# A change to a kernel

A Trainium2 kernel in raw Bass. Each change is traced through the code before it is run; then its result is given, and at the end why.

## The inputs

From the reference program:

~~~python
D_MODEL = 1024
BATCH = 1
SEQ = 512
DEPTH = 1
CONV_CH = D_MODEL
CONV_K = 31
HEAD_DIM = 128
N_HEADS = D_MODEL // HEAD_DIM
DELTA_W = N_HEADS * HEAD_DIM
SHORT_CONV = 5
N_DIR = 2
CHUNK = 64
D_FF = -(-8 * D_MODEL // (3 * 256)) * 256
PLE_DIM = 256
NORM_EPS = 1e-6
LN_EPS = 1e-5
IN_SIZES = (CONV_CH, CONV_CH, DELTA_W, DELTA_W, DELTA_W, DELTA_W,
            N_DIR * N_HEADS, N_DIR * N_HEADS, D_MODEL, D_MODEL)
IN_TOTAL = sum(IN_SIZES)
POOL_WINDOWS = (2, 4, 8, 16)
POOL_WIDTH = D_MODEL // 2
POOL_GROUP = POOL_WIDTH // len(POOL_WINDOWS)
HEAD_DIM_2 = 64
N_HEADS_2 = (D_MODEL // 2) // HEAD_DIM_2
N_KV_HEADS = 2
ATTN_WIDTH = N_HEADS_2 * HEAD_DIM_2
KV_WIDTH = N_KV_HEADS * HEAD_DIM_2
WINDOW = 128
BLOCK = 128
ROPE_THETA = 500000.0
ROT_DIM = HEAD_DIM_2 // 4
MIX_WIDTH = POOL_WIDTH + ATTN_WIDTH
IN_WIDTH = POOL_WIDTH + ATTN_WIDTH + 2 * KV_WIDTH
D_FF_2 = 2816
EPS = 1e-6
NEG_INF = -1e30
_drawn_inputs = setup_inputs
def setup_inputs(seed=0):
    out = dict(first_inputs(seed))
    for name, value in second_inputs(seed + 1).items():
        if name != "x":
            out[name + "_2"] = value
    return out
def setup_inputs(seed=0):
    import zlib
    import numpy as np
    out = dict(_drawn_inputs(seed))
    spreads = {}
    factors = {'conv_dw_b': 5.456,
     'conv_ln_b': 8.0,
     'delta_norm_g': 3.019,
     'g_pl': 5.85,
     'sinks_2': 5.755,
     'ffn2_post_2': 3.535}
    for name, (base, spread) in spreads.items():
        noise = np.random.default_rng([zlib.crc32(name.encode()), seed]).standard_normal(out[name].shape)
        drawn = base * np.exp(spread * noise) if base else spread * noise
        out[name] = __import__('jax').numpy.asarray(drawn.astype(out[name].dtype))
    for name, factor in factors.items():
        out[name] = (out[name] * factor).astype(out[name].dtype)
    return out
~~~

## The kernel

This version passes the check below. Parts that the changes do not touch are left out, as marked.

~~~python
import numpy as np
import concourse.bass as bass
from concourse import mybir
from contextlib import ExitStack
F32 = mybir.dt.float32
F32R = mybir.dt.float32r
ALU = mybir.AluOpType
ACT = mybir.ActivationFunctionType
P = 128
T = 512
D = 1024
KT = D // P
FT = 2816 // P
KH = FT // 2
H = 8
HH = 4
NC = T // P
# ... lines 18 to 37 left out
def constant_table():
# ... lines 39 to 45 left out
    for lv in range(LEVELS):
        s = 1 << lv
        same = row // (2 * s) == col // (2 * s)
        low = same & (row // s % 2 == 1) & (col // s % 2 == 0)
        up = same & (row // s % 2 == 0) & (col // s % 2 == 1)
        at = C_LVL + lv * 2 * W64
# ... lines 52 to 68 left out
        self.src, self.cols, self.at = [], [], {}
    def add(self, name, src, cols):
        self.at[name] = len(self.src)
        self.src.append(src)
        self.cols.append(cols)
class Outs:
    def __init__(self):
        self.reader, self.at = [], {}
    def add(self, name, reader):
        self.at[name] = len(self.reader)
        self.reader.append(reader)
    def count(self, o):
        return self.reader[:o + 1].count(self.reader[o])
def build(nc, a, out):
    ctx = ExitStack()
    with ctx:
        sems = {}
        def S(name):
            if name not in sems:
                sems[name] = ctx.enter_context(nc.semaphore(name))
            return sems[name]
# ... lines 90 to 92 left out
        def at(name, cols, dtype=F32, offset=None, shape=None):
# ... lines 94 to 103 left out
        a_hi = at("a_hi", KT * T, F32R, shape=[P, KT, T])
        a_lo = at("a_lo", KT * T, F32R, shape=[P, KT, T])
        X_OFF = base[0]
# ... lines 107 to 110 left out
        gate_p = at("gate_p", 59)
        eps_t = gate_p[:, 33:37]
        tmp1 = at("tmp1", T)
        tmp2 = at("tmp2", T)
        sq = at("sq", 2 * T, shape=[P, 2, T])
        acc = at("acc", T)
        rstd = at("rstd", T)
        nst = at("nst", 16, shape=[P, 2, 8])
        ost = at("ost", 8 * NC, shape=[P, 8 * NC])
        R_OFF = base[0]
        ident = consts[:, C_ID:C_ID + P]
        ones = consts[:, C_ONE:C_ONE + P]
        tri = [consts[:, C_TRI + d * P:C_TRI + (d + 1) * P] for d in range(2)]
        id64 = consts[:, C_I64:C_I64 + W64]
        def v(name, t):
            return vec[:, t, VEC.index(name):VEC.index(name) + 1]
# ... lines 127 to 134 left out
        oT = at("oT", KT * T, offset=X_OFF, shape=[P, KT, T])
        gat = at("gat", 6 * 64, shape=[P, 6, NC, 16])
        D_OFF = base[0]
        J = 2 * HH
# ... lines 139 to 193 left out
        pB = ctx.enter_context(nc.psum_tensor("pB", [P, J, P], F32))
        pC = ctx.enter_context(nc.psum_tensor("pC", [P, J, P], F32))
        c0 = pC[:, 0:HH, :].rearrange("p (j a) b -> p (j a b)", a=1).rearrange("p (j c) -> p j c", c=W64)
# ... lines 197 to 202 stand in the diff
        spill_z = nc.dram_tensor("spill_z", [H, P, T], F32, kind="Internal").ap()
        spill_p = nc.dram_tensor("spill_p", [KT, P, T], F32, kind="Internal").ap()
        U = Units()
# ... lines 206 to 239 left out
        for key in MIX:
# ... lines 241 to 245 left out
        O = Outs()
        AUX = {}
        def aux(key, reader):
            O.add(key, reader)
            AUX[key] = len(AUX)
        for t in range(KT):
            O.add(("pl", t), "A")
        for t in range(KT):
# ... lines 254 to 277 stand in the diff
            O.add(("wo", i), "D")
        def ffn_outs(f):
            for m in range(FT):
                O.add(("fg" + f, m), "D")
                O.add(("fu" + f, m), "D")
# ... lines 283 to 298 left out
        for i, key in enumerate(MFILL):
# ... lines 300 to 315 left out
        UNIT = 3 * KT
        assert sum(GAP) == 4 * UNIT and taps_unit * (KT - 2) + 4 * sum(TAP) >= len(TAPS)
        def cslot(t):
            return cacc[:, t, :] if t < 2 else cpad[:, t - 2, 0:T]
        def csum_in(t):
            return oT[:, KT - 1] if t == KT - 1 else cslot(t)
        def wait(eng, name, value):
            if not isinstance(value, int) or value > 0:
                eng.wait_ge(S(name), value)
        def ev_wait(eng, key):
            o = O.at[key]
            eng.wait_ge(S("ev" + O.reader[o]), O.count(o))
        def unit_out(eng, key, n=None):
            eng.wait_ge(S("gemm"), (U.at[key] if n is None else n) + 1)
        def aux_out(eng, key):
# ... lines 331 to 336 stand in the diff
        pb2 = pB[:, :, :].rearrange("p (b h k) c -> p b h k c", b=2, h=2)
# ... lines 338 to 340 left out
        def filler(R):
            name, i = (("gate", 4 * R) if R < 4 else ("z", 4 * (R - 4)) if R < 6 else ("co", 4 * (R - 6)))
# ... lines 343 to 352 left out
        tmps = (tmp1, tmp2)
        SETS = ["h", "conv", "o", "ffn0", "pg", "ffn1", "mix", "out", "ffn2"]
        def set_count(s, t):
            return SETS.index(s) * KT + t + 1
        block = ctx.enter_context(nc.Block())
        @block.sync
        def _(sp):
# ... lines 360 to 364 left out
            def side(t, src, ready):
                sp.wait_ge(S(ready[0]), ready[1])
                sp.dma_start(tmps[t % 2][:], src).then_inc(S(f"side{t % 2}"), 16)
            def ev(key):
                return ("ev" + O.reader[O.at[key]], O.count(O.at[key]))
            sp.dma_start(praw[:], a["p"]).then_inc(S("in_p"), 16)
            load(0)
            sp.dma_start(xin[:], a["x"]).then_inc(S("in_x"), 16)
            sp.dma_start(consts[:], a["consts"]).then_inc(S("in_c"), 16)
            sp.dma_start(vec[:], a["vec"]).then_inc(S("in_v"), 16)
            load(1)
            sp.dma_start(swt[:], a["swt"]).then_inc(S("in_s"), 16)
            sp.dma_start(gate_p[:], a["gate_p"]).then_inc(S("in_g"), 16)
            for n in range(2, U.at[("fg0", 0)] + 4):
# ... lines 379 to 388 stand in the diff
                            sp.wait_ge(S("o_acc"), 8)
                        else:
                            sp.wait_ge(S("yv"), t - 1)
                        sp.dma_start(gst[:, t % 2], spill_g[KT + t]).then_inc(S(f"sgb{t % 2}"), 16)
# ... lines 393 to 395 left out
                if n == U.at[("glb", 5)]:
                    sp.wait_ge(S("plf"), KT)
                    sp.dma_start(spill_p.rearrange("t p n -> p t n"), ptile[:]).then_inc(S("spp"), 16)
# ... lines 399 to 421 left out
        def _(pe):
            def begin(key):
                o = O.at[key]
                if o >= 2:
                    q = o - 2
                    pe.wait_ge(S("ev" + O.reader[q]), O.count(q))
                return pg[:, o % 2, :]
# ... lines 429 to 438 left out
            def fresh(s):
                return ("a_lo", set_count(s, 0))
# ... lines 441 to 444 left out
            def unit(key, act=None, part=None, ready=None):
                n = U.at[key]
                if part is None or part[0] == 0:
                    pe.wait_ge(S("w_lo"), n + 1)
                    begin(key)
                ins = products(n, act or act_a(), KT, bank(key), w_tile, part, ready=ready)
                if part is None or part[1] == UNIT:
                    ins.then_inc(S("gemm"), 1)
            def column_sums(key, src, lhs=ones):
                pe.matmul(begin(key), lhs, src, start=True, stop=True).then_inc(S("aux"), 1)
            def token_sums(dst, srcs):
                for c in range(NC):
                    for q, src in enumerate(srcs):
                        ins = pe.matmul(dst[:, c:c + 1], src[:, c * P:(c + 1) * P], ones[:, 0:1], start=q == 0,
                                        stop=q == len(srcs) - 1)
                return ins
            def spread(dst, factors):
                for c in range(NC):
                    ins = pe.matmul(dst[:, c * P:(c + 1) * P], factors[:, c:c + 1].to_broadcast([P, P]), ident,
                                    start=True, stop=True)
                return ins
# ... lines 466 to 495 left out
            for c in range(NC):
                tok = slice(c * P, (c + 1) * P)
                for k in range(KT):
                    for p_, (b, w) in enumerate(((a_hi, w_hi), (a_lo, w_hi), (a_hi, w_lo))):
                        ins = pe.matmul(dst[:, c * 32:(c + 1) * 32], b[:, k, tok],
# ... lines 501 to 512 stand in the diff
                    pe.wait_ge(S("s_upd"), NC - 1)
                for hh in range(HH + 1):
# ... lines 515 to 520 stand in the diff
                            ins = token_sums(nb[:, NC * i:NC * i + NC], (sq[:, i, :],))
                        ins.then_inc(S("l2s"), 1)
                    if hh < HH:
                        unit(("qkv", 3 * h + 1))
                    if hh:
                        pe.wait_ge(S("l2i"), h)
# ... lines 527 to 534 stand in the diff
                        for c in range(NC):
                            ins = pe.transpose(trb[:, 0, c * P:(c + 1) * P], kT[:, hh - 1, c * P:(c + 1) * P], ident)
                        ins.then_inc(S("trp"), 1)
                        pe.wait_ge(S("silu"), 3 * h)
                        for c in range(NC):
                            ins = pe.transpose(trb[:, 1, c * P:(c + 1) * P],
                                               sacc[:, (h - 1) % 2, 2, c * P:(c + 1) * P], ident)
# ... lines 542 to 548 stand in the diff
                    return pe.transpose(dst, src, id64[s, :])
# ... lines 550 to 558 left out
            def delta(R):
                half, r = divmod(R, NC)
                prob = [(j, j // HH, j % HH, chunk(j // HH, r)) for j in range(J)]
                wait(pe, "g_all", 1)
                wait(pe, "o_acc", R)
                if r == 0:
                    pe.wait_ge(S("trc"), 2 * HH * (half + 1))
                for j, d, hh, c in prob:
                    g_col = gat[:, 0, c, d * 8 + HH * half + hh:d * 8 + HH * half + hh + 1]
                    ins = pe.matmul(pA[:, j, :], g_col.to_broadcast([P, P]), tri[d], start=True, stop=True)
                ins.then_inc(S("grow"), 1)
                for j, d, hh, c in prob:
                    tok = slice(c * P, (c + 1) * P)
                    ins = pe.matmul(pB[:, j, :], kT[:, hh, tok], kT[:, hh, tok], start=True, stop=True)
# ... lines 573 to 643 left out
            qkv(0)
# ... lines 645 to 667 stand in the diff
            def ffn(f, nu, s):
                def step(i):
                    for j in range(4):
# ... lines 671 to 675 left out
                        else:
                            o = O.at[(nm, 2 + j // 2)]
                            pe.wait_ge(S("evD"), O.count(o - 2) - 4 + 4 * i)
# ... lines 679 to 683 left out
                        products(U.at[(nm, j // 2)], act_a(), KT, dst, w_tile,
                                 (NORM_AT, UNIT) if first and j == 1 else None,
                                 ready=fresh(s) if first and j == 0 else None).then_inc(S("gemm"), 1)
# ... lines 687 to 790 left out
        def _(act):
# ... lines 792 to 810 left out
            def root(nu):
                act.wait_ge(S("nsum"), nu + 1)
                act.activation(nst[:, 0, 0:NC], nb[:, 0:NC], ACT.Sqrt, scale=1.0 / (P * NORMS[nu]),
                               bias=eps_t[:, 0:1]).then_inc(S("root"), 1)
            def high_o(h):
                act.wait_ge(S("on_z"), h + 1)
                act.activation(a_hi[:, h], oT[:, h], ACT.Copy).then_inc(S("a_hi"), 1)
# ... lines 818 to 837 left out
            for t in range(KT):
                after(("glb", t))
                if t >= 2:
                    ev_wait(act, ("gla", t - 2))
                act.activation(tmps[t % 2][:], bank(("glb", t)), ACT.Sigmoid).then_inc(S("evA"), 1)
# ... lines 843 to 847 left out
            act.activation(gat[:, 5, 0, :], gate_p[:, 0:16], ACT.Exp).then_inc(S("gA"), 1)
            act.wait_ge(S("gD"), 1)
            act.activation(gat[:, 2], gat[:, 3], ACT.Exp).then_inc(S("gA"), 1)
            act.wait_ge(S("gA"), 2)
            act.activation(gat[:, 4], gat[:, 2], ACT.Ln, bias=1.0).then_inc(S("gA"), 1)
            ev_wait(act, ("ab",))
            act.activation(gat[:, 1], gat[:, 1], ACT.Sigmoid).then_inc(S("gA"), 1)
            aux_out(act, ("gc",))
            b = bank(("gc",))
            act.activation(gat[:, 2], quad(b[:, 0:64], NC), ACT.Copy).then_inc(S("gA"), 1)
            act.activation(gat[:, 4], quad(b[:, 64:128], NC), ACT.Copy).then_inc(S("evA"), 1)
            act.wait_ge(S("gA"), 5)
            act.activation(gat[:, 3], gat[:, 2], ACT.Exp).then_inc(S("gA"), 1)
            ev_wait(act, ("gc",))
            act.activation(gat[:, 5], gat[:, 4], ACT.Exp).then_inc(S("gA"), 1)
            act.wait_ge(S("gD"), 3)
            act.activation(gat[:, 4], gat[:, 4], ACT.Exp).then_inc(S("g_all"), 1)
            def qkv(half):
                def padded(h, i):
                    key = ("qkv", 3 * h + i)
                    unit_out(act, key)
                    if h == 0 and i == 0:
                        act.wait_ge(S("a_lo"), KT)
                        act.wait_ge(S("spp"), 16)
                    wait(act, "stap", SK * (3 * (h - 1) + i + 1))
                    act.activation(pad[:, i, SP_:SP_ + T], bank(key), ACT.Copy).then_inc(S("evA"), 1)
                    after(key)
                def silu(h, i):
                    act.wait_ge(S("stap"), SK * (3 * h + i + 1))
                    y = sacc[:, h % 2, i]
                    act.activation(y, y, ACT.Silu).then_inc(S("silu"), 1)
                    if i < 2:
# ... lines 880 to 885 stand in the diff
                        if hh == 0 and half:
# ... lines 887 to 892 stand in the diff
                        for i, s in enumerate((float(P), 1.0)):
# ... lines 894 to 901 stand in the diff
                    if hh:
                        if half and hh == 1:
# ... lines 904 to 906 left out
                        for i, dst in enumerate((ktok, vtok)):
# ... lines 908 to 926 stand in the diff
            def delta(R):
                half, r = divmod(R, NC)
                act.wait_ge(S("pre"), 3 * R + 1)
                wait(act, "o", R)
                act.activation(qd[:], pA[:], ACT.Exp).then_inc(S("eg"), 1)
                act.wait_ge(S("pre"), 3 * R + 2)
                act.activation(en[:], en[:], ACT.Exp, scale=-1.0).then_inc(S("en"), 1)
                act.wait_ge(S("pre"), 3 * R + 3)
                act.activation(et[:], et[:], ACT.Exp).then_inc(S("et"), 1)
                act.wait_ge(S("L"), R + 1)
                wait(act, "ls", LEVELS * R)
                act.activation(lc[lo], en[lo, :, lo], ACT.Copy)
                act.activation(lc[hi_], en[hi_, :, hi_], ACT.Copy).then_inc(S("lc"), 1)
                gap(R, 0)
                gap(R, 1)
                for lv in range(1, LEVELS):
                    act.wait_ge(S("y"), LEVELS * R + lv + 1)
                    act.activation(yb[:], c0, ACT.Copy).then_inc(S("ycp"), 1)
                    gap(R, 2 * lv)
                    gap(R, 2 * lv + 1)
                act.wait_ge(S("yf"), R + 1)
                act.activation(yb[lo, 0:HH], c0[lo, 0:HH], ACT.Copy)
                act.activation(yb[hi_, HH:J], c0[hi_, HH:J], ACT.Copy).then_inc(S("ycp"), 1)
                gap(R, 12)
                gap(R, 13)
                act.wait_ge(S("wt"), R + 1)
                act.activation(kb[:, 0:HH], pA[:, 0:HH], ACT.Copy, scale=-1.0)
                act.activation(kb[:, HH:J], pA[:, HH:J], ACT.Copy, scale=-1.0).then_inc(S("wtcp"), 1)
                gap(R, 14)
                gap(R, 15)
                act.wait_ge(S("vn"), R + 1)
                act.activation(bv[:, 0:HH], pB[:, 0:HH], ACT.Copy)
                act.activation(bv[:, HH:J], pB[:, HH:J], ACT.Copy).then_inc(S("vcp"), 1)
                gap(R, 16)
                gap(R, 17)
            qkv(0)
# ... lines 963 to 997 stand in the diff
                act.wait_ge(S("yv"), t + 1)
                act.activation(yb_hi[:, t], ya[:, t], ACT.Copy).then_inc(S("yb_hi"), 1)
            def xset(s, t, g, nu):
                act.activation(a_hi[:, t], x[:, t], ACT.Copy, scale=v(g, t)).then_inc(S("a_hi"), 1)
                square(nu, t, x[:, t])
            for t in range(KT):
                after(("wo", t))
                ev_wait(act, ("wo", t))
# ... lines 1006 to 1125 left out
        def _(dve):
# ... lines 1127 to 1139 left out
                dve.tensor_copy(rstd[:], nb).then_inc(S("rstd"), 1)
                dve.wait_ge(S("rstd"), nu + 1)
            def low(s, t, src, scale=None):
                dve.wait_ge(S("a_hi"), set_count(s, t))
                if scale is None:
                    ins = dve.tensor_tensor(a_lo[:, t], src, a_hi[:, t].bitcast(F32), ALU.subtract)
                else:
                    ins = dve.scalar_tensor_tensor(a_lo[:, t], src, scale, a_hi[:, t].bitcast(F32),
                                                   ALU.mult, ALU.subtract)
                ins.then_inc(S("a_lo"), 1)
# ... lines 1150 to 1190 left out
                dve.tensor_tensor(cpad[:, t, CP:CP + T], bank(("gla", t)), tmps[t % 2][:], ALU.mult)\
# ... lines 1192 to 1206 left out
            dve.tensor_tensor(gat[:, 2], ab[:, :, 0:16], dt, ALU.add).then_inc(S("gd"), 1)
            dve.tensor_copy(gat[:, 1], ab[:, :, 16:32]).then_inc(S("evD"), 1)
            dve.wait_ge(S("gd"), 1)
            dve.scalar_tensor_tensor(gat[:, 3], gat[:, 2], -1.0, gat[:, 2], ALU.mult, ALU.min).then_inc(S("gd"), 1)
            dve.wait_ge(S("gd"), 2)
            dve.tensor_scalar(gat[:, 0], gat[:, 2], 0.0, None, ALU.max).then_inc(S("gD"), 1)
            dve.wait_ge(S("gD"), 1)
            dve.wait_ge(S("gA"), 3)
            dve.tensor_tensor(gat[:, 0], gat[:, 0], gat[:, 4], ALU.add).then_inc(S("gD"), 1)
            dve.wait_ge(S("gD"), 2)
            ea = gat[:, 5, 0, :].unsqueeze(1).to_broadcast([P, NC, 16])
            dve.scalar_tensor_tensor(gat[:, 0], gat[:, 0], -1.0, ea, ALU.mult, ALU.mult).then_inc(S("g_raw"), 1)
# ... lines 1219 to 1224 stand in the diff
                    ev_wait(dve, ("qkv", n))
                    if h == 0 and i == 0:
# ... lines 1227 to 1229 left out
                    if i < 2:
                        wait(dve, "qk_fin", 2 * (h - 2) + i + 1)
                    else:
                        wait(dve, "trp", 2 * (h - 1))
# ... lines 1234 to 1241 left out
                for hh in range(HH + 1):
                    h = HH * half + hh
                    if hh < HH:
                        after(("qkv", 3 * h))
                        if hh == 0 and half:
                            dve.wait_ge(S("o"), 4)
                            dve.memset(pad[:, :, 0:SP_], 0.0)
                            dve.memset(pad[:, :, SP_ + T:], 0.0).then_inc(S("pzero"), 1)
                            dve.wait_ge(S("pzero"), 2)
                        short_taps(h, 0)
# ... lines 1252 to 1257 stand in the diff
                        for i, dst in enumerate((qT, kT)):
                            dve.wait_ge(S("l2f"), 2 * (h - 1) + i + 1)
                            if half and hh == 1:
                                dve.wait_ge(S("qdm"), 4)
                            dve.tensor_tensor(dst[:, hh - 1], sacc[:, (h - 1) % 2, i], l2b[:, i], ALU.mult)\
                                .then_inc(S("qk_fin"), 1)
                    if hh < HH:
# ... lines 1265 to 1280 stand in the diff
            def delta(R):
                half, r = divmod(R, NC)
                def scal(k, j):
                    d, hh = divmod(j, HH)
                    q = d * 8 + HH * half + hh
                    return gat[:, k, chunk(d, r), q:q + 1]
                dve.wait_ge(S("grow"), R + 1)
                if r == 0:
                    dve.wait_ge(S("g_all"), 1)
                    dve.wait_ge(S("trc"), 2 * HH * (half + 1))
                wait(dve, "o", R)
                for d in range(2):
                    sl, q = slice(d * HH, d * HH + HH), d * 8 + HH * half
                    ins = dve.tensor_tensor(et[:, sl], pA[:, sl], gat[:, 2, chunk(d, r), q:q + HH].unsqueeze(2)
                                            .to_broadcast([P, HH, P]), ALU.subtract)
                ins.then_inc(S("pre"), 1)
                dve.wait_ge(S("pre"), 3 * R + 1)
                wait(dve, "vn", R)
# ... lines 1299 to 1304 stand in the diff
                    ins = dve.scalar_tensor_tensor(en[:, j], pB[:, j], scal(1, j), en[:, j], ALU.mult, ALU.mult)
                ins.then_inc(S("L"), 1)
# ... lines 1307 to 1312 left out
                dve.tensor_tensor(ub[:], i64, c0, ALU.subtract).then_inc(S("u_upd"), 1)
# ... lines 1314 to 1367 left out
            for R in range(4):
# ... lines 1369 to 1401 stand in the diff
                dve.wait_ge(S(f"sgb{t % 2}"), 16 * (t // 2 + 1))
                dve.tensor_tensor(gst[:, t % 2], bank(("do", t)), gst[:, t % 2], ALU.mult).then_inc(S("evD"), 1)
                ev_wait(dve, ("do", t))
                dve.tensor_tensor(ya[:, t], ya[:, t], gst[:, t % 2], ALU.add).then_inc(S("yv"), 1)
                dve.wait_ge(S("yb_hi"), t + 1)
                dve.tensor_tensor(yb_lo[:, t], ya[:, t], yb_hi[:, t].bitcast(F32), ALU.subtract)\
                    .then_inc(S("yb_lo"), 1)
# ... lines 1409 to 1415 stand in the diff
                def step(i):
                    for q in range(2):
                        n = U.at[("fg" + f, q)]
                        du = O.at[("fu" + f, q)]
# ... lines 1420 to 1428 left out
                        dve.tensor_tensor(tmp1[:], bg, rstd[:], ALU.mult).then_inc(S("evD"), 1)
# ... lines 1430 to 1433 left out
                        dve.tensor_tensor(tmp2[:], bu, rstd[:], ALU.mult).then_inc(S("evD"), 1)
# ... lines 1435 to 1529 left out
                dve.tensor_tensor(dst, bank(key), rstd[:], ALU.mult).then_inc(S("evD"), 1)
# ... lines 1531 to 1545 left out
            def bias(s):
# ... lines 1547 to 1560 left out
                dve.tensor_tensor(sml[:, 3, s], sml[:, 1, s], nsink[:, i], ALU.subtract).then_inc(S("bias"), 1)
# ... lines 1562 to 1612 left out
        def _(pool):
# ... lines 1614 to 1617 left out
                    pool.tensor_tensor(acc[:], acc[:], sq[:, t % 2, :], ALU.add).then_inc(S("add"), 1)
            def delta(R):
                half, r = divmod(R, NC)
# ... lines 1621 to 1674 left out
            for R in range(4):
                if R == 0:
                    pool.wait_ge(S("g_all"), 1)
# ... lines 1678 to 1681 left out
            for t in range(1, KT):
                wait(pool, "csum", t - 1)
                pool.tensor_tensor(acc[:], cslot(0) if t == 1 else acc[:], csum_in(t), ALU.add)\
                    .then_inc(S("csum"), 1)
# ... lines 1686 to 1692 stand in the diff
                adds(nu)
            pool.wait_ge(S("uzero"), 1)
            for g in reversed(range(PT_)):
                ev_wait(pool, ("mu", g))
                wait(pool, "wd", PT_ - 1 - g)
# ... lines 1698 to 1709 left out
def kernel(**inputs):
# ... lines 1711 to 1739 left out
    w2, half = f["w_in_2"][0], D // 2
# ... lines 1741 to 1771 left out
~~~

## The check

Each version is built for the chip and then run in the instruction-level simulator with its race detector on. The run must end, and the outputs must be finite and agree with the reference within bounds. A version can fail by a data race, a semaphore race, a deadlock, NaN or inf, wrong values, a read of memory that it has not written, or a refusal by the build. The simulator fills memory that was never written with NaN and refuses most reads of bytes that still belong to an earlier tile.

## Change 1, to the kernel above

~~~diff
--- before.py
+++ after.py
@@ -197,6 +197,7 @@
         ctr = pB[:, 0:HH, :].rearrange("p (j a) b -> p (j a b)", a=1).rearrange("p (j c) -> p j c", c=W64)
         l2b = pC[:, :, :].rearrange("p (b k) c -> p b (k c)", b=2)
         trb = pA[:, :, :].rearrange("p (b k) c -> p b (k c)", b=2)
+        nb2 = pB[:, 0:HH, :].rearrange("p j c -> p (j c)")
         nb = pB[:, HH:J, :].rearrange("p j c -> p (j c)")
         c1 = pC[:, HH:J, :].rearrange("p (j a) b -> p (j a b)", a=1).rearrange("p (j c) -> p j c", c=W64)
         spill_g = nc.dram_tensor("spill_g", [16, P, T], F32, kind="Internal").ap()
@@ -254,24 +255,23 @@
             O.add(("glb", t), "A")
             O.add(("gla", t), "D")
         O.add(("ab",), "D")
-        aux(("gc",), "A")
         def qkv_outs(half):
             for q in range(3 * HH):
                 O.add(("qkv", 3 * HH * half + q), "A")
+                if q == half == 0:
+                    aux(("gc",), "A")
+                if half and q == 6:
+                    aux(("mean",), "A")
+            if half:
+                aux(("var",), "A")
         qkv_outs(0)
         for i in range(16):
             O.add(("gate", i), "A")
         qkv_outs(1)
-        aux(("mean",), "A")
-        for i in range(4):
-            O.add(("z", i), "A")
-        aux(("var",), "A")
-        for i in range(4, 8):
+        for i in range(8):
             O.add(("z", i), "A")
         for i in range(8):
             O.add(("co", i), "D")
-        for h in range(H):
-            aux(("on", h), "D")
         for i in range(8):
             O.add(("do", i), "D")
         for i in range(8):
@@ -331,6 +331,8 @@
             eng.wait_ge(S("aux"), AUX[key] + 1)
         def bank(key):
             return pg[:, O.at[key] % 2, :]
+        def onb(h):
+            return (trb, l2b)[h // 2 % 2][:, h % 2]
         def quad(ap, n=HH):
             return ap.rearrange("p (n c) -> p n c", n=n)
         pa2 = pA[:, :, :].rearrange("p (b h k) c -> p b h (k c)", b=2, h=2)
@@ -379,10 +381,10 @@
                 for t in range(KT):
                     if n == U.at[("co", max(t - 1, 0))] + 4:
                         if t < 2:
-                            sp.wait_ge(S(f"spill{t}"), 16 * 12)
-                        side(t, spill_g[t], ("spill1", 16 * 12) if t < 2 else ev(("co", t - 2)))
-                    if n == U.at[("do", 0)] + 4:
-                        side(t, spill_z[t], ev(("co", 6 + t)) if t < 2 else ("on_z", t - 1))
+                            sp.wait_ge(S(f"spill{t}"), 16 * 10)
+                        side(t, spill_g[t], ("spill1", 16 * 10) if t < 2 else ev(("co", t - 2)))
+                    if n == U.at[("do", 0)] + 4 and t >= HH:
+                        side(t, spill_z[t], ev(("co", 2 + t)) if t < 6 else ("on_z", t - 1))
                     if n == U.at[("do", max(t - 1, 0))] + 4:
                         if t < 2:
                             sp.wait_ge(S("s_upd"), 6)
@@ -501,12 +503,18 @@
                                         w[:, n % 2, k * 32:(k + 1) * 32],
                                         start=k == 0 and p_ == 0, stop=k == KT - 1 and p_ == 2)
             ins.then_inc(S("gemm"), 1)
-            pe.wait_ge(S("g_raw"), 1)
-            dst = begin(("gc",))
-            for d in range(2):
-                pe.matmul(quad(dst[:, 0:64], NC)[:, :, d * 8:d * 8 + 8], tri[d], gat[:, 0, :, d * 8:d * 8 + 8],
-                          start=True, stop=True)
-            pe.matmul(quad(dst[:, 64:128], NC), ones, gat[:, 0], start=True, stop=True).then_inc(S("aux"), 1)
+            def decay_sums():
+                pe.wait_ge(S("g_raw"), 1)
+                dst = begin(("gc",))
+                for d in range(2):
+                    pe.matmul(quad(dst[:, 0:64], NC)[:, :, d * 8:d * 8 + 8], tri[d], gat[:, 0, :, d * 8:d * 8 + 8],
+                              start=True, stop=True)
+                pe.matmul(quad(dst[:, 64:128], NC), ones, gat[:, 0], start=True, stop=True).then_inc(S("aux"), 1)
+            def output_sums(h0, h1):
+                for h in range(h0, h1):
+                    pe.wait_ge(S("onsq"), h + 1)
+                    b, c = (nb2, tmps) if h < HH else (nb, (sq[:, 0, :], sq[:, 1, :]))
+                    token_sums(b[:, NC * (h % HH):NC * (h % HH) + NC], (c[h % 2],)).then_inc(S("ons"), 1)
             def qkv(half):
                 if half:
                     pe.wait_ge(S("o_acc"), NC)
@@ -515,6 +523,14 @@
                     h = HH * half + hh
                     if hh < HH:
                         unit(("qkv", 3 * h))
+                    if h == 0:
+                        decay_sums()
+                    if half and hh == 2:
+                        pe.wait_ge(S("csum"), KT - 1)
+                        column_sums(("mean",), acc[:])
+                    if half and hh == HH:
+                        pe.wait_ge(S("cva"), KT - 1)
+                        column_sums(("var",), rstd[:])
                     if hh:
                         pe.wait_ge(S("l2sq"), 2 * h)
                         for i in range(2):
@@ -527,8 +543,16 @@
                         wait(pe, "qk_fin", 2 * (h - 1))
                         for i in range(2):
                             spread(l2b[:, i], nst[:, 1, NC * i:NC * i + NC]).then_inc(S("l2f"), 1)
+                    if half and hh == 0:
+                        output_sums(0, 2)
                     if hh < HH:
                         unit(("qkv", 3 * h + 2))
+                    if half and hh == 0:
+                        output_sums(2, HH)
+                    if half and hh:
+                        pe.wait_ge(S("on_r"), 1)
+                        wait(pe, "on_g", hh - 1)
+                        spread(nb2, ost[:, NC * (hh - 1):NC * hh]).then_inc(S("onf"), 1)
                     if hh:
                         pe.wait_ge(S("qk_fin"), 2 * h)
                         wait(pe, "trc", 2 * (h - 1))
@@ -542,7 +566,7 @@
                         ins.then_inc(S("trp"), 1)
             def gap(R, g):
                 for key, q, e in parts(R, g):
-                    unit(key, part=(q, e))
+                    unit(key, part=(q, e), ready=fresh("conv") if key == ("co", 0) else None)
             halves = (slice(0, W64), slice(W64, P))
             def turned(dst, src, s):
                 if s == halves[0]:
@@ -645,23 +669,18 @@
             for R in range(4):
                 delta(R)
             qkv(1)
-            pe.wait_ge(S("csum"), KT - 1)
-            column_sums(("mean",), acc[:])
-            delta(4)
-            pe.wait_ge(S("cva"), KT - 1)
-            column_sums(("var",), rstd[:])
-            delta(5)
-            pe.wait_ge(S("a_lo"), set_count("conv", KT - 1))
-            delta(6)
-            delta(7)
-            for h in range(H):
-                pe.wait_ge(S("onsq"), h + 1)
-                token_sums(nb[:, NC * h:NC * h + NC], (sq[:, h % 2, :],)).then_inc(S("ons"), 1)
-            pe.wait_ge(S("on_r"), 1)
-            for h in range(H):
-                spread(begin(("on", h)), ost[:, NC * h:NC * h + NC]).then_inc(S("aux"), 1)
-            for t in range(KT):
-                unit(("do", t), ready=None if t else fresh("o"))
+            for R in range(4, 8):
+                delta(R)
+            output_sums(HH, H)
+            for t in range(2):
+                unit(("do", t), part=(0, UNIT // 2), ready=fresh("o"))
+            pe.wait_ge(S("on_r"), 2)
+            for h in range(HH, H):
+                spread(onb(h), ost[:, NC * h:NC * h + NC]).then_inc(S("onf"), 1)
+            for t in range(2):
+                unit(("do", t), part=(UNIT // 2, UNIT), ready=fresh("o"))
+            for t in range(2, KT):
+                unit(("do", t))
             for t in range(KT):
                 unit(("wo", t), ((lambda k: yb_hi[:, k, :]), (lambda k: yb_lo[:, k, :])),
                      ready=None if t else ("yb_lo", 1))
@@ -880,6 +899,21 @@
                         act.wait_ge(S("silu"), 3 * h + i + 1)
                         wait(act, "l2s", h)
                         act.activation(sq[:, i, :], y, ACT.Square).then_inc(S("l2sq"), 1)
+                def head_squares(h0, h1):
+                    for g in range(h0, h1):
+                        act.wait_ge(S("o_acc"), NC)
+                        if g < 2:
+                            act.wait_ge(S(f"spill{g}"), 16 * 8)
+                        else:
+                            act.wait_ge(S("ons"), g - 1)
+                        act.activation(tmps[g % 2][:], oT[:, g], ACT.Square).then_inc(S("onsq"), 1)
+                def conv_squares(t0, t1):
+                    for t in range(t0, t1):
+                        act.wait_ge(S("xc"), t + 1)
+                        if t > 2:
+                            act.wait_ge(S("cva"), t - 2)
+                        act.activation(rstd[:] if t == 0 else tmps[t % 2][:], cslot(t), ACT.Square)\
+                            .then_inc(S("cvs"), 1)
                 for hh in range(HH + 1):
                     h = HH * half + hh
                     if hh < HH:
@@ -887,6 +921,17 @@
                             act.wait_ge(S("o"), 4)
                             act.wait_ge(S("s_upd"), 3)
                         padded(h, 0)
+                    if half and hh == 0:
+                        head_squares(0, 2)
+                    if half and hh == 2:
+                        aux_out(act, ("mean",))
+                        act.activation(acc[:], bank(("mean",)), ACT.Copy, scale=1.0 / D).then_inc(S("evA"), 1)
+                    if half and hh == 3:
+                        conv_squares(0, 4)
+                    if half and hh == HH:
+                        aux_out(act, ("var",))
+                        act.activation(acc[:], bank(("var",)), ACT.Sqrt, scale=1.0 / D, bias=eps_t[:, 3:4])\
+                            .then_inc(S("evA"), 1)
                     if hh:
                         silu(h - 1, 2)
                         act.wait_ge(S("l2s"), h)
@@ -894,8 +939,16 @@
                             c = slice(NC * i, NC * i + NC)
                             ins = act.activation(nst[:, 0, c], nb[:, c], ACT.Sqrt, scale=s, bias=eps_t[:, 1 + i:2 + i])
                         ins.then_inc(S("l2r"), 1)
+                    if half and hh == 1:
+                        act.wait_ge(S("ons"), HH)
+                        act.activation(ost[:, 0:HH * NC], nb2[:, 0:HH * NC], ACT.Sqrt, scale=1.0 / P,
+                                       bias=eps_t[:, 0:1]).then_inc(S("on_root"), 1)
                     if hh < HH:
                         padded(h, 1)
+                        if half and hh == 0:
+                            head_squares(2, HH)
+                        if half and hh == 3:
+                            conv_squares(4, KT)
                         silu(h, 0)
                         padded(h, 2)
                         silu(h, 1)
@@ -908,19 +961,33 @@
                             act.wait_ge(S("trp"), 2 * (h - 1) + i + 1)
                             act.activation(dst[:, hh - 1], quad(trb[:, i], NC), ACT.Copy).then_inc(S("trc"), 1)
             spilled = [0]
+            CA = {1: (0, 1), 3: (2,), 5: (3,), 7: (4,), 9: (5,), 11: (6,), 15: (7,)}
             def gap(R, g):
+                if R == 5:
+                    for t in CA.get(g, ()):
+                        act.wait_ge(S("xn"), t + 1)
+                        act.activation(cslot(t), cslot(t), ACT.Silu, scale=v("ln_g", t), bias=v("ln_b", t))\
+                            .then_inc(S("ca"), 1)
                 for key in filled(R, g):
                     after(key)
                     if key[0] == "co":
                         continue
                     k = spilled[0]
                     spilled[0] += 1
-                    if k >= 2:
+                    if k < 2:
+                        ev_wait(act, ("gla", 6 + k))
+                    elif k < 16:
                         act.wait_ge(S(f"spill{k % 2}"), 16 * (k // 2))
+                    elif k < 18:
+                        act.wait_ge(S("cva"), KT - 1)
+                    elif k < 22:
+                        act.wait_ge(S("on_z"), k - 17)
                     else:
-                        ev_wait(act, ("gla", 6 + k))
+                        act.wait_ge(S(f"spill{k % 2}"), 16 * (k // 2 - 2))
                     func, dst = (ACT.Sigmoid, spill_g[key[1]]) if key[0] == "gate" else (ACT.Silu, spill_z[key[1]])
                     act.activation(tmps[k % 2][:], bank(key), func).then_inc(S("evA"), 1)
+                    if key[0] == "z" and key[1] < HH:
+                        continue
                     ev_wait(act, key)
                     act.dma_start(dst, tmps[k % 2][:]).then_inc(S(f"spill{k % 2}"), 16)
             lo, hi_ = slice(0, W64), slice(W64, P)
@@ -963,35 +1030,22 @@
             for R in range(4):
                 delta(R)
             qkv(1)
-            aux_out(act, ("mean",))
-            act.activation(acc[:], bank(("mean",)), ACT.Copy, scale=1.0 / D).then_inc(S("evA"), 1)
-            for t in range(KT):
-                act.wait_ge(S("xc"), t + 1)
-                if t > 2:
-                    act.wait_ge(S("cva"), t - 2)
-                act.activation(rstd[:] if t == 0 else sq[:, t % 2, :], cslot(t), ACT.Square).then_inc(S("cvs"), 1)
-            delta(4)
-            aux_out(act, ("var",))
-            act.activation(acc[:], bank(("var",)), ACT.Sqrt, scale=1.0 / D, bias=eps_t[:, 3:4]).then_inc(S("evA"), 1)
-            delta(5)
-            for t in range(KT):
-                act.wait_ge(S("xn"), t + 1)
-                act.activation(cslot(t), cslot(t), ACT.Silu, scale=v("ln_g", t), bias=v("ln_b", t))\
-                    .then_inc(S("ca"), 1)
-            for t in range(KT):
-                act.wait_ge(S("ca"), t + 1)
-                act.activation(a_hi[:, t], cslot(t), ACT.Copy).then_inc(S("a_hi"), 1)
-            delta(6)
-            delta(7)
-            for h in range(H):
-                act.wait_ge(S("o_acc"), 8)
-                if h >= 2:
+            for R in range(4, 8):
+                if R == 6:
+                    for t in range(KT):
+                        act.wait_ge(S("ca"), t + 1)
+                        act.activation(a_hi[:, t], cslot(t), ACT.Copy).then_inc(S("a_hi"), 1)
+                delta(R)
+            act.wait_ge(S("o_acc"), 8)
+            for h in range(HH, H):
+                if h >= HH + 2:
                     act.wait_ge(S("ons"), h - 1)
                 act.activation(sq[:, h % 2, :], oT[:, h], ACT.Square).then_inc(S("onsq"), 1)
+                high_o(h - HH)
             act.wait_ge(S("ons"), H)
-            act.activation(ost[:], nb[:, 0:8 * NC], ACT.Sqrt, scale=1.0 / P, bias=eps_t[:, 0:1])\
+            act.activation(ost[:, HH * NC:], nb[:, 0:HH * NC], ACT.Sqrt, scale=1.0 / P, bias=eps_t[:, 0:1])\
                 .then_inc(S("on_root"), 1)
-            for h in range(H):
+            for h in range(HH, H):
                 high_o(h)
             for t in range(KT):
                 after(("do", t))
@@ -1219,6 +1273,11 @@
             dve.wait_ge(S("gA"), 7)
             dve.tensor_tensor(gat[:, 4], gat[:, 4], gat[:, 2], ALU.subtract).then_inc(S("gD"), 1)
             dve.tensor_tensor(gat[:, 3], gat[:, 3], gat[:, 1], ALU.mult).then_inc(S("g_k"), 1)
+            def scaled(h, factors):
+                dve.wait_ge(S("onf"), h + 1)
+                dve.scalar_tensor_tensor(oT[:, h], oT[:, h], gate_p[:, 32:33], factors, ALU.mult, ALU.mult)\
+                    .then_inc(S("on_g"), 1)
+                dve.wait_ge(S("on_g"), h + 1)
             def qkv(half):
                 def short_taps(h, i):
                     n = 3 * h + i
@@ -1252,6 +1311,9 @@
                     if hh:
                         dve.wait_ge(S("l2r"), h)
                         dve.reciprocal(nst[:, 1], nst[:, 0]).then_inc(S("l2i"), 1)
+                    if half and hh == 1:
+                        dve.wait_ge(S("on_root"), 1)
+                        dve.reciprocal(ost[:, 0:HH * NC], ost[:, 0:HH * NC]).then_inc(S("on_r"), 1)
                     if hh < HH:
                         after(("qkv", 3 * h + 1))
                     if hh:
@@ -1265,16 +1327,33 @@
                         short_taps(h, 1)
                         after(("qkv", 3 * h + 2))
                         short_taps(h, 2)
+                    if half and hh:
+                        scaled(hh - 1, nb2)
+                    if half and hh == 2:
+                        ev_wait(dve, ("mean",))
+                        for t in range(KT):
+                            dve.tensor_tensor(cslot(t), csum_in(t), acc[:], ALU.subtract).then_inc(S("xc"), 1)
+            XN = (2, 4, 6, 8, 10, 12, 14, 16)
             def gap(R, g):
                 done = [] if g % 2 and g < len(GAP) - 1 else \
                     [key for q in range(max(g - 2 + g % 2, 0), g + g % 2) for key in filled(R, q)]
                 for key in done:
                     after(key)
+                    t = key[1]
                     if key[0] == "co":
-                        t = key[1]
                         unit_out(dve, key)
                         dve.wait_ge(S(f"side{t % 2}"), 16 * (t // 2 + 1))
                         dve.tensor_tensor(ya[:, t], bank(key), tmps[t % 2][:], ALU.mult).then_inc(S("evD"), 1)
+                    if key[0] == "z" and t < HH:
+                        ev_wait(dve, key)
+                        dve.tensor_tensor(oT[:, t], oT[:, t], tmps[t % 2][:], ALU.mult).then_inc(S("on_z"), 1)
+                if R == 4 and g == 1:
+                    ev_wait(dve, ("var",))
+                    dve.reciprocal(rstd[:], acc[:]).then_inc(S("rv"), 1)
+                    dve.wait_ge(S("rv"), 1)
+                if R == 4 and g in XN:
+                    t = XN.index(g)
+                    dve.tensor_tensor(cslot(t), cslot(t), rstd[:], ALU.mult).then_inc(S("xn"), 1)
                 if R < 4:
                     taps(TAP[g])
             lo_, hi_ = slice(0, W64), slice(W64, P)
@@ -1299,6 +1378,9 @@
                 dve.tensor_scalar(en[:], et[:], 0.0, None, ALU.max).then_inc(S("pre"), 1)
                 dve.wait_ge(S("pre"), 3 * R + 2)
                 dve.tensor_scalar(et[:], et[:], 0.0, None, ALU.min).then_inc(S("pre"), 1)
+                if R == 6:
+                    for t in range(KT):
+                        low("conv", t, cslot(t))
                 dve.wait_ge(S("gram"), R + 1)
                 dve.wait_ge(S("en"), R + 1)
                 for j in range(J):
@@ -1369,33 +1451,19 @@
                 delta(R)
             assert done_taps[0] == len(TAPS)
             qkv(1)
-            ev_wait(dve, ("mean",))
-            for t in range(KT):
-                dve.tensor_tensor(cslot(t), csum_in(t), acc[:], ALU.subtract).then_inc(S("xc"), 1)
-            delta(4)
-            ev_wait(dve, ("var",))
-            dve.reciprocal(rstd[:], acc[:]).then_inc(S("rv"), 1)
-            dve.wait_ge(S("rv"), 1)
-            for t in range(KT):
-                dve.tensor_tensor(cslot(t), cslot(t), rstd[:], ALU.mult).then_inc(S("xn"), 1)
-            delta(5)
-            for t in range(KT):
-                low("conv", t, cslot(t))
-            delta(6)
-            delta(7)
-            dve.wait_ge(S("on_root"), 1)
-            dve.reciprocal(ost[:], ost[:]).then_inc(S("on_r"), 1)
-            for h in range(H):
-                aux_out(dve, ("on", h))
-                dve.scalar_tensor_tensor(oT[:, h], oT[:, h], gate_p[:, 32:33], bank(("on", h)), ALU.mult, ALU.mult)\
-                    .then_inc(S("evD"), 1)
-                ev_wait(dve, ("on", h))
-                dve.wait_ge(S(f"side{h % 2}"), 16 * (4 + h // 2 + 1))
-                dve.tensor_tensor(oT[:, h], oT[:, h], tmps[h % 2][:], ALU.mult).then_inc(S("on_z"), 1)
-                if h >= 2:
-                    low("o", h - 2, oT[:, h - 2])
-            low("o", H - 2, oT[:, H - 2])
-            low("o", H - 1, oT[:, H - 1])
+            for R in range(4, 8):
+                delta(R)
+            for h in range(HH):
+                low("o", h, oT[:, h])
+            dve.wait_ge(S("on_root"), 2)
+            dve.reciprocal(ost[:, HH * NC:], ost[:, HH * NC:]).then_inc(S("on_r"), 1)
+            for h in range(HH, H + 1):
+                if h < H:
+                    scaled(h, onb(h))
+                    dve.wait_ge(S(f"side{h % 2}"), 16 * (4 + (h - HH) // 2 + 1))
+                    dve.tensor_tensor(oT[:, h], oT[:, h], tmps[h % 2][:], ALU.mult).then_inc(S("on_z"), 1)
+                if h > HH:
+                    low("o", h - 1, oT[:, h - 1])
             for t in range(KT):
                 after(("do", t))
                 unit_out(dve, ("do", t))
@@ -1409,7 +1477,7 @@
             for t in range(KT):
                 after(("wo", t))
                 unit_out(dve, ("wo", t))
-                dve.wait_ge(S(f"side{t % 2}"), 16 * (8 + t // 2 + 1))
+                dve.wait_ge(S(f"side{t % 2}"), 16 * (6 + t // 2 + 1))
                 dve.tensor_tensor(x[:, t], bank(("wo", t)), tmps[t % 2][:], ALU.add).then_inc(S("evD"), 1)
                 low("ffn0", t, x[:, t], v("g_ffn", t))
             def ffn(f, nu, g):
@@ -1686,7 +1754,7 @@
             for t in range(1, KT):
                 pool.wait_ge(S("cvs"), t + 1)
                 wait(pool, "cva", t - 1)
-                pool.tensor_tensor(rstd[:], rstd[:], sq[:, t % 2, :], ALU.add).then_inc(S("cva"), 1)
+                pool.tensor_tensor(rstd[:], rstd[:], tmps[t % 2][:], ALU.add).then_inc(S("cva"), 1)
             for R in range(4, 8):
                 delta(R)
             for nu in range(2, 8):
~~~

### Trace

1. The hunks, in order.
 - Views: `nb2 = pB[:, 0:HH, :]` is added. `pB` is [128, 8, 128] F32, 4 KiB per partition, so `nb2` is its first bank and `nb` its second.
 - Output order: `gc` moves after qkv 0, `mean` after qkv 18, `var` after qkv 23. The `("on", h)` entries go.
 - Helper: `onb(h)` selects a bank of `trb` (pA) or `l2b` (pC).
 - Sync queue: spill counts go from 12 to 10, and only z4..z7 are reloaded.
 - PE: `decay_sums` and `output_sums` appear. Inside `qkv(1)` come mean, var and per-head spreads into `nb2`. `gap` gains a ready wait, and the tail is reordered.
 - ACT: `head_squares`, `conv_squares`, mean, var and `on_root` move into `qkv(1)`. Conv silu moves into gaps of R=5, and tmps reuse waits change.
 - DVE: `scaled`, mean subtraction, gap work for z and `xn`, low conv at R=6, and a new tail. The side count goes from 8 to 6.
 - Pool: the variance adds read `tmps`.

2. Output order. `begin` waits for the output two places back.
 - Aux indices are gc 0, mean 1, var 2, matching PE issue order.
 - At hh=2 PE issues unit 18, then mean, whose begin waits for qkv 17. ACT runs `padded(6,0)` and then evacuates mean. Unit 20 waits for mean.
 - At hh=4 var follows qkv 23 and waits for qkv 22, which ACT evacuates in hh=3.
 - Is there a cycle? `conv_squares(0, 4)` waits for xc 1..4 from DVE hh=2, which waits for mean. None appears here.

3. Spill counts. Gates take k=0..15, 8 stores on each semaphore. z0..z3 take k=16..19 and skip the store. z4..z7 take k=20..23, 2 stores each, giving 10 each and matching `16 * 10`.
 - At k=22 the wait is `16 * (22 // 2 - 2)` = 144, nine stores: eight gates plus z4. Correct.
 - Side loads per semaphore are 4 for co and 2 for z4..z7, so `16 * (6 + t // 2 + 1)` for wo matches.

4. tmps during `qkv(1)`.
 - `head_squares(0, 2)` waits for spill 16*8, every gate store. Heads 2 and 3 wait for ons 1 and 2.
 - `conv_squares` t=1 writes tmps[1], last read by the head 3 sums; ACT has already waited `ons` HH for `on_root`. Closed.
 - z0 and z1 wait for `cva` 7, after Pool's last tmps read. z2..z5 wait for on_z 1..4 (k-17), the DVE multiply that read the same slot. Closed.

5. rstd and acc. The mean copy into `acc` follows the mean matmul through aux. The var copy into `acc` follows all eight xc subtractions, since cvs and cva 7 need xc 8. rstd is rewritten at R=4 g=1 after var's evacuation, hence after the var matmul. Closed.

6. `nb2` at entry. PE has waited o_acc 4 before `qkv(1)`, and the R=3 output products use `bv`, the copy of pB. Sums for heads 0..3 take columns 0..15, one single-matmul group per column, so clearing bits between groups loses nothing. ACT reads them after `ons` 4. The spread at hh=1 waits `on_r` 1, which follows `on_root`. Closed.

7. `nb2` during the loop. At hh=1,2,3,4 PE waits `wait(pe, "on_g", hh - 1)`, i.e. 0,1,2,3, then spreads head hh-1 and increments onf. DVE's `scaled(hh-1, nb2)` waits onf hh, reads all 512 columns of `nb2`, and increments on_g. Spreads 1, 2 and 3 are therefore ordered behind reads 0, 1 and 2. What orders the next writer behind read 3, which raises on_g to 4?

8. Next PE writer. After hh=4, PE goes to `delta(4)`. Its printed lines run unbroken: `wait(pe, "g_all", 1)`, `wait(pe, "o_acc", R)` (4, already met), `pe.wait_ge(S("trc"), 16)`, eight matmuls into `pA` incrementing `grow`, then `pe.matmul(pB[:, j, :], kT..., kT...)` for j=0..7. j=0..3 write exactly `nb2`. No on_g wait is there.

9. Could an earlier wait carry the order?
 - PE at hh=4 spreads `nb2` (onf 4), waits `qk_fin` 16, transposes K, waits `silu` 24, and transposes V.
 - DVE at hh=4 takes l2i, then the two qk_fin increments to 16, and only then reaches `scaled(3, nb2)`, because the scaled block stands after the qk_fin loop. qk_fin 16 thus precedes the read and says nothing of its completion.
 - silu 24 comes from ACT `silu(7, 2)`, which waits for stap from DVE's hh=3 taps, again earlier than the read.
 - trc 16 comes from ACT after trp 16. The ACT steps in hh=4 are var, silu, l2r and the trb copies. var depends on cva, hence on xc at DVE's hh=2. The partly omitted ACT block sits around `if half and hh == 1`; the printed hh=4 steps name no on_g.
 - o_acc 4 dates from R=3.
 No printed wait on PE's path includes on_g 4 or a DVE increment behind it.

10. Does DVE's own wait help? `dve.wait_ge(S("on_g"), h + 1)` inside `scaled` holds only DVE. DVE's delta then waits `grow` 5 for pA, but PE issues the gram matmuls right after the grow matmuls and needs no reply from DVE. The DVE read of `nb2` for head 3 and the PE write of pB[:, 0:4] are unordered. In the old code DVE's last PSUM read in `qkv` was `l2b` in pC, covered by qk_fin 16, and `nb` was read by ACT before l2i. pB then had no late reader. The Trainium skill's PSUM page states that a TensorE write and a VectorE read of one bank and quadrant must be kept apart by semaphore, and that the hardware does not arbitrate.

11. Timing. The read starts near qk_fin 16, while PE still has two transpose groups and ACT copies to pass, so the read may finish first in practice. That is no ordering: a delayed DVE would let the grams replace head 3's factors. A race detector judges the missing edge.

12. Remaining places.
 - Before R=6, ACT rewrites a_hi after evacuating z7, so its readers have finished. DVE's low conv waits a_hi. co 0 waits fresh("conv") per k.
 - In the tail, `onb` maps heads 4,5 to pC and 6,7 to pA, each in its own bank. PE waits on_r 2, which follows on_root 2 and DVE's completed deltas.
 - GAP placement is left out, so the fit of XN and CA cannot be recounted. Their semaphores (xn, ca, on_z) still order the data.

13. Weighing. The counts, aux order and tmps reuse close. The one open edge is the reuse of pB's first bank: head 3's `scaled` read against the gram matmuls of `delta(4)`, with on_g 4 awaited by nobody on PE. It is met at the start of the second delta half, before any output is compared. The forecast is a data race on PSUM.

Verdict before the run: it fails with a data race (chance of passing: 10 in 100).

### Result

The version deadlocked.

~~~text
DeadlockException: Deadlock detected!
simulate(): machine quiescent with 10 timeline(s) still parked — deadlock:
  Core 0: ACT waits for an instruction of its own.
  The program has branches, so an instruction said to be still to come may never run.
  Core 0: ACT is stuck at I-10236 (Activation, kernel.py:881): evA (Sem131) is 17 and must be >= 18. ACT I-10242 (Activation, kernel.py:892) would add 1, but comes 3 instructions after this wait, on the same engine; 78 more instructions would add to it.
  Core 0: PE is stuck at I-1387 (EventSemaphore, just before kernel.py:438): w_lo (Sem110) is 23 and must be >= 24. DVE I-12593 (TensorTensor, kernel.py:1184) would add 1, but comes 2 instructions after I-12590, where DVE is stuck; 179 more instructions would add to it.
  Core 0: DVE is stuck at I-12590 (TensorTensor, kernel.py:1274): gA (Sem198) is 6 and must be >= 7. ACT I-10236 (Activation, kernel.py:881) would add 1, but ACT is stuck at it.
  Core 0: SP is stuck at I-182 (DMACopy, kernel.py:365): w_lo (Sem110) is 23 and must be >= 24. DVE I-12593 (TensorTensor, kernel.py:1184) would add 1, but comes 2 instructions after I-12590, where DVE is stuck; 179 more instructions would add to it.
  Core 0
~~~

## Trying a fix

ACT sits at its wait for evA 18, `ev_wait(act, ("gc",))`. By output order, pl gives 8, glb 8, qkv 0 the 17th and gc the 18th. The change puts `gc` behind qkv 0 there and on PE, but ACT still copies gc before `qkv(0)`, so that copy makes 17 and `padded(0, 0)`, the 18th, stands behind the wait. DVE needs gA 7 from ACT; PE and SP need w_lo 24 from DVE. The early 17 also tells PE and DVE falsely that qkv 0 is evacuated. ACT must copy qkv 0 first. Placed before `aux_out(act, ("gc",))`, the copy asks little new, since PE runs that unit before gc; `after` stays put. Steps 7 to 10 of the trace show another missing order, mended too: PE must await on_g 4 before `delta(4)` overwrites `nb2`.

~~~diff
--- before.py
+++ after.py
@@ -586,4 +586,6 @@
                 wait(pe, "g_all", 1)
                 wait(pe, "o_acc", R)
+                if R == HH:
+                    pe.wait_ge(S("on_g"), HH)
                 if r == 0:
                     pe.wait_ge(S("trc"), 2 * HH * (half + 1))
@@ -872,4 +874,8 @@
             ev_wait(act, ("ab",))
             act.activation(gat[:, 1], gat[:, 1], ACT.Sigmoid).then_inc(S("gA"), 1)
+            unit_out(act, ("qkv", 0))
+            act.wait_ge(S("a_lo"), KT)
+            act.wait_ge(S("spp"), 16)
+            act.activation(pad[:, 0, SP_:SP_ + T], bank(("qkv", 0)), ACT.Copy).then_inc(S("evA"), 1)
             aux_out(act, ("gc",))
             b = bank(("gc",))
@@ -887,6 +893,6 @@
                     unit_out(act, key)
                     if h == 0 and i == 0:
-                        act.wait_ge(S("a_lo"), KT)
-                        act.wait_ge(S("spp"), 16)
+                        after(key)
+                        return
                     wait(act, "stap", SK * (3 * (h - 1) + i + 1))
                     act.activation(pad[:, i, SP_:SP_ + T], bank(key), ACT.Copy).then_inc(S("evA"), 1)
~~~

qkv 0 now raises evA to 17 and gc to 18, as the output order counts, so ACT reaches gA 7 and frees DVE, PE and SP. The on_g 4 wait follows onf 4 on PE, so it closes no cycle. The earlier write to `pad` could meet a left-out reader of the same bytes, and the later half never ran: gap placement and bank reuse there could hide another fault. A pass is somewhat more likely than not. Chance of passing: 64 in 100.

The patched version passed the check.

The run confirms that the patched order finishes with agreeing values; the patched version was not run on a chip. Taking the qkv 0 copy ahead of `gc` cures the deadlock and keeps the change whole. ACT's copies of `gc`, and the exponentials that follow them, now stand behind that copy and its waits for a_lo and spp. The `on_g` wait was never tested alone, so the run does not prove that it was needed, though the code calls for it.

## Why change 1 failed

The rule comes from the code and the message: evA counts an output by its place among the outputs with the same reader, so that reader's own queue must drain them in the listed order. Before the change `gc` stood ahead of qkv 0 both in the list and on ACT.

The second rule is that a bank's next writer on another engine must be ordered behind its last read, by one wait or by a chain of them. Before the change `qk_fin` covered DVE's last PSUM read in `qkv`, and that read was in pC.

A chip would hang too, since the Trainium skill's TensorE page calls the ScalarE queue strict FIFO and its page on hangs names unsatisfiable waits as a cause.

The trace in hindsight. Step 2 went wrong by omission. Its line "Aux indices are gc 0, mean 1, var 2, matching PE issue order." is true, but it says nothing of the evA ordinals. For `gc` the step compared the new list with the producer alone, looked for a cycle only around `mean` and `var`, and did not replay ACT's queue from its start. The unchanged lines `aux_out(act, ("gc",))` and `ev_wait(act, ("gc",))` are printed before ACT's `qkv(0)`, which would have shown the miscount. Step 13's "The counts, aux order and tmps reuse close" is false for this reason, and so is its "The one open edge".

The `nb2` race of steps 7 to 10 is a reasoned second fault. No run reported it, as the deadlock comes first, and the patched version closes it with `pe.wait_ge(S("on_g"), HH)`. Step 13 forecast it as the failure, although the `gc` wait stands earlier and fails on every schedule.

Step 12 also swaps two tensors. In `onb`, `(trb, l2b)[h // 2 % 2]` gives `trb`, in pA, for heads 4 and 5 and `l2b`, in pC, for heads 6 and 7. The four heads still have a bank each, so this slip did not hide the deadlock.

To carry over. When an output moves in a list whose positions become semaphore counts, replay the reader engine's own instruction order against the list, unchanged lines included, and recount every wait and increment from the moved entry on.
